# A change to a kernel

A Trainium2 kernel in Tile. Each change is traced through the code before it is run; then its result is given, and at the end why.

## The inputs

From the reference program:

~~~python
D_MODEL = 2048
BATCH = 1
SEQ = 256
DEPTH = 2
DEC_BATCH = 1
DEC_SEQ = 32
PAST_LEN = 256
CHUNK = 64
N_AB_LAYERS = (DEPTH + 1) // 2
N_ATT_LAYERS = DEPTH // 2
RMS_EPS = 1e-6
MIX_WIDTH = D_MODEL
H_RET = 4
DV_RET = MIX_WIDTH // 2 // H_RET
DK_RET = DV_RET
H_GLA = 4
DV_GLA = MIX_WIDTH // 2 // H_GLA
DK_GLA = DV_GLA // 2
GLA_GATE_RANK = 16
GLA_GATE_TAU = 16.0
ROPE_BASE = 10000.0
AB_SPLIT = (H_RET * DK_RET, H_RET * DK_RET, H_RET * DV_RET, H_RET * DV_RET,
            H_GLA * DK_GLA, H_GLA * DK_GLA, H_GLA * DV_GLA, H_GLA * DV_GLA, GLA_GATE_RANK)
AB_IN_WIDTH = 2 * H_RET * DK_RET + 2 * H_RET * DV_RET + 2 * H_GLA * DK_GLA + 2 * H_GLA * DV_GLA + GLA_GATE_RANK
H_ATT = 16
DH_ATT = MIX_WIDTH // H_ATT
LEFT_CHUNKS = 8
MAX_REL = 256
NEG_INF = -1e30
D_FF = 5632
CONV_W = 3
kernel_name = "hybrid_streaming_retention_gla_chunkattn_convffn_step"
~~~

The reference program's inputs, by name, type and shape:

~~~text
x_prompt: float32 [1, 256, 2048]
x_sample: float32 [1, 32, 2048]
state_ret: float32 [1, 1, 4, 256, 256]
state_gla: float32 [1, 1, 4, 128, 256]
cache_attn_k: float32 [1, 1, 256, 16, 128]
cache_attn_v: float32 [1, 1, 256, 16, 128]
state_ffn_conv: float32 [2, 1, 2, 5632]
norm_mix_g: float32 [2, 2048]
w_in_ab: float32 [1, 2048, 7184]
gla_gate_w2: float32 [1, 16, 512]
gla_gate_b: float32 [1, 512]
ret_norm_g: float32 [1, 256]
gla_norm_g: float32 [1, 256]
w_out_ab: float32 [1, 2048, 2048]
w_qkv_att: float32 [1, 2048, 6144]
rel_bias_att: float32 [1, 16, 513]
w_out_att: float32 [1, 2048, 2048]
norm_ffn_g: float32 [2, 2048]
w_ffn_up: float32 [2, 2048, 11264]
ffn_conv_w: float32 [2, 3, 5632]
ffn_conv_b: float32 [2, 5632]
w_ffn_down: float32 [2, 5632, 2048]
norm_final_g: float32 [2048]
~~~

## The kernel

This version passes the check below.

~~~python
import numpy as np
import concourse.bass as bass
from concourse import mybir
F32 = mybir.dt.float32
F32R = mybir.dt.float32r
U32 = mybir.dt.uint32
AF = mybir.ActivationFunctionType
ALU = mybir.AluOpType
PSUM = bass.MemoryType.PSUM
P = 128
D = 2048
KD = D // P
TP = 256
TS = 32
T = TP + TS
FF = 5632
NF = FF // P
HALF = NF // 2
EPS = 1e-6
H_RET = 4
H_GLA = 4
H_ATT = 16
RANK = 16
N_FIRST = 2
WCH = 8
LEVELS = (128, 64, 32, 16, 8, 4, 2)
RELW = 2 * 256 + 1 + TS
NEG = -1e30
GRP = P // TS
KEPT = 2 * GRP
QUARTER = [slice(i * TS, (i + 1) * TS) for i in range(GRP)]
QA, KA, VA, GA, QB, KB, VB, GB = 0, 8, 16, 24, 32, 36, 40, 48
class Trunk:
    def __init__(self, tc, a, ctx):
        self.tc, self.nc, self.a = tc, tc.nc, a
        pool = lambda name, bufs, **kw: ctx.enter_context(tc.tile_pool(name=name, bufs=bufs, **kw))
        self.cp = pool("const", 1)
        self.wp = pool("wts", 4)
        self.sp = pool("small", 2)
        self.acc_ps = pool("acc", 4, space=PSUM)
        self.mm_ps = pool("mm", 4, space=PSUM)
    def const(self, name, shape, dt=F32, src=None, eng=None):
        t = self.cp.tile(shape, dt, name=name, tag=name)
        if src is not None:
            (eng or self.nc.gpsimd).dma_start(t, src)
        return t
    def weights(self, src, n, lo=False):
        nc = self.nc
        w = self.wp.tile([P, WCH, P], F32, name="w", tag="w", bufs=4)[:, :n, :]
        h = self.wp.tile([P, WCH, P], F32R, name="wh", tag="wh", bufs=3)[:, :n, :]
        l = self.wp.tile([P, WCH, P], F32R, name="wl", tag="wl", bufs=3)[:, :n, :]
        nc.sync.dma_start(w, src)
        nc.scalar.copy(h, w)
        nc.vector.tensor_tensor(l, w, h.bitcast(F32), op=ALU.subtract)
        return h, l
    def project(self, src, xh, xl, nk, k0=0, chunks=None, part=None, ps=None):
        if ps is None:
            ps = self.acc_ps.tile([P, 512], F32, name="acc", tag="acc")[:, :T]
        chunks = chunks or range(0, nk, WCH)
        for c in chunks if part is None else chunks[part : part + 1]:
            n = min(WCH, nk - c)
            h, l = self.weights(src[:, k0 + c : k0 + c + n, :], n)
            for j in range(n):
                first, last = c == chunks[0] and j == 0, c == chunks[-1] and j == n - 1
                self.passes(ps, h[:, j, :], l[:, j, :], xh[c + j], xl[c + j], first, last)
        return ps
    def input_product(self, w):
        return self.project(w, self.xh, self.xl, KD)
    def passes(self, ps, h, l, xh, xl, first, last):
        nc = self.nc
        nc.tensor.matmul(ps, lhsT=h, rhs=xh, start=first, stop=False)
        nc.tensor.matmul(ps, lhsT=h, rhs=xl, start=False, stop=False)
        nc.tensor.matmul(ps, lhsT=l, rhs=xh, start=False, stop=last)
    def first_products(self, src, xw, lo_h):
        nc = self.nc
        ps = [self.acc_ps.tile([P, 512], F32, name="acc", tag="acc")[:, :T] for _ in range(N_FIRST + 1)]
        cuts = (0, 1, 2, 4, 6, 8, 10, 12, 14, 16)
        for _ in range(10):
            nc.tensor.matmul(self.mm()[:, :P], lhsT=self.ones, rhs=self.ones, start=True, stop=True)
        for c, (i, j) in enumerate(zip(cuts, cuts[1:])):
            n = j - i
            nc.sync.dma_start(xw[:, i:j, :], src[:, i:j, :])
            w = xw[:, i:j, T : T + N_FIRST * P].rearrange("p k (o m) -> p k o m", o=N_FIRST)
            wlo = xw[:, i:j, T + N_FIRST * P :]
            lo = lo_h[:, i:j, :]
            tile = lambda tag: self.wp.tile([P, WCH, P], F32R, name=tag, tag=tag, bufs=3)[
                :, : N_FIRST * n, :
            ].rearrange("p (k o) m -> p k o m", o=N_FIRST)
            h, l = tile("wh"), tile("wl")
            for k in range(i, j):
                self.gain_in(k, 0)
                if k == i:
                    if c:
                        nc.scalar.copy(h, w)
                    else:
                        nc.vector.tensor_copy(h, w)
                    nc.vector.tensor_tensor(l, w, h.bitcast(F32), op=ALU.subtract)
                    nc.gpsimd.tensor_copy(lo[:, :, :RANK], wlo)
                    nc.gpsimd.tensor_tensor(
                        lo[:, :, RANK : 2 * RANK], wlo, lo[:, :, :RANK].bitcast(F32), op=ALU.subtract
                    )
                first, last = k == 0, k == KD - 1
                at = k - i
                for o in range(N_FIRST):
                    nc.tensor.matmul(ps[o], lhsT=h[:, at, o, :], rhs=self.xh[k], start=first, stop=False)
                for o in range(N_FIRST):
                    nc.tensor.matmul(ps[o], lhsT=h[:, at, o, :], rhs=self.xl[k], start=False, stop=False)
                for o in range(N_FIRST):
                    nc.tensor.matmul(ps[o], lhsT=l[:, at, o, :], rhs=self.xh[k], start=False, stop=last)
                nc.tensor.matmul(ps[-1], lhsT=lo[:, at, :], rhs=self.xh[k], start=first, stop=False)
                nc.tensor.matmul(ps[-1], lhsT=lo[:, at, :], rhs=self.xl[k], start=False, stop=last)
            if j == 12:
                self.first_square(xw[:, :, :T], 0)
        return ps
    def first_squares(self, x):
        nc = self.nc
        for c in range(4, KD, 4):
            self.first_square(x, c)
            nc.vector.tensor_tensor(x[:, 0:4, :], x[:, 0:4, :], x[:, c : c + 4, :], op=ALU.add)
        nc.vector.tensor_tensor(x[:, 0:2, :], x[:, 0:2, :], x[:, 2:4, :], op=ALU.add)
        nc.vector.tensor_tensor(x[:, 0, :], x[:, 0, :], x[:, 1, :], op=ALU.add)
        self.ssq = x[:, 0, :]
    def first_square(self, x, c):
        self.nc.scalar.activation(x[:, c : c + 4, :], x[:, c : c + 4, :], AF.Square)
    def mm(self):
        return self.mm_ps.tile([P, 512], F32, name="mm", tag="mm")
    def split(self, h, l, v):
        self.nc.scalar.copy(h, v)
        self.nc.vector.tensor_tensor(l, v, h.bitcast(F32), op=ALU.subtract)
    def rsqrt(self, out, ms_ps, inv_n, p=P, n=T, tag="rs"):
        nc = self.nc
        v = self.sp.tile([p, n], F32, name="rv", tag=tag + "v", bufs=1)
        s = self.sp.tile([p, n], F32, name="rsq", tag=tag + "s", bufs=1)
        y = self.sp.tile([p, n], F32, name="ry", tag=tag + "y", bufs=1)
        nc.vector.tensor_scalar(v, ms_ps, inv_n, EPS, op0=ALU.mult, op1=ALU.add)
        nc.scalar.activation(s, v, AF.Sqrt)
        nc.vector.reciprocal(y, s)
        nc.vector.tensor_tensor(s, y, y, op=ALU.mult)
        nc.vector.scalar_tensor_tensor(s, s, -0.5, v, op0=ALU.mult, op1=ALU.mult)
        nc.vector.scalar_tensor_tensor(out, s, 1.5, y, op0=ALU.add, op1=ALU.mult)
    def norm_in(self, k, n):
        self.gain_in(k, n)
        self.square_in(k)
    def gain_in(self, k, n):
        nc = self.nc
        g = self.gains[:, n, k : k + 1]
        nc.scalar.activation(self.xh[k], self.x[k], AF.Copy, scale=g)
        nc.vector.scalar_tensor_tensor(
            self.xl[k], self.x[k], g, self.xh[k].bitcast(F32), op0=ALU.mult, op1=ALU.subtract
        )
    def square_in(self, k, apart=False):
        nc = self.nc
        if apart:
            self.sq_last = self.sp.tile([P, T], F32, name="sql", tag="sq", bufs=2)
            nc.scalar.activation(self.sq_last, self.x[k], AF.Square)
        elif k == 0:
            self.ssq = self.sp.tile([P, T], F32, name="ssq", tag="ssq", bufs=2)
            nc.scalar.activation(self.ssq, self.x[k], AF.Square)
        else:
            sq = self.sp.tile([P, T], F32, name="sq", tag="sq", bufs=2)
            nc.scalar.activation(sq, self.x[k], AF.Square)
            nc.vector.tensor_tensor(self.ssq, self.ssq, sq, op=ALU.add)
    def norm_stat(self):
        self.nc.scalar.copy(self.R, self.norm_spread(self.norm_sums()))
    def norm_sums(self):
        nc = self.nc
        m = T // 3
        ps = self.mm()
        parts = [self.ssq] + ([self.sq_last] if self.sq_last is not None else [])
        for t in range(3):
            for i, x in enumerate(parts):
                nc.tensor.matmul(
                    ps[:m, t : t + 1], lhsT=x[:, t * m : (t + 1) * m], rhs=self.ones[:, :1],
                    start=i == 0, stop=i == len(parts) - 1,
                )
        r = self.sp.tile([m, 3], F32, name="rn", tag="rn", bufs=1)
        self.rsqrt(r, ps[:m, :3], 1.0 / D, m, 3, "rn")
        d = self.sp.tile([m, 3, m], F32, name="rd", tag="rd", bufs=1)
        nc.vector.tensor_tensor(
            d,
            self.ident[:m, None, :m].to_broadcast([m, 3, m]),
            r[:, :, None].to_broadcast([m, 3, m]),
            op=ALU.mult,
        )
        return d
    def norm_spread(self, d):
        nc = self.nc
        m = T // 3
        ps = self.mm()[:, :T]
        for t in range(3):
            nc.tensor.matmul(
                ps[:, t * m : (t + 1) * m], lhsT=self.ones[:m, :], rhs=d[:, t, :], start=True, stop=True
            )
        return ps
    def run(self, ctx):
        nc, a = self.nc, self.a
        self.xh = [self.const(f"xh{k}", [P, T], F32R) for k in range(KD)]
        self.xl = [self.const(f"xl{k}", [P, T], F32R) for k in range(KD)]
        self.bh_all = self.const("bh", [P, KD, T], F32R)
        self.bl_all = self.const("bl", [P, KD, T], F32R)
        self.bh = [self.bh_all[:, k, :] for k in range(KD)]
        self.bl = [self.bl_all[:, k, :] for k in range(KD)]
        self.R = self.const("R", [P, T])
        self.ones = self.const("ones", [P, P])
        nc.vector.memset(self.ones, 1.0)
        self.gains = self.const("gains", [P, 5, KD], F32, a["gains"], nc.scalar)
        self.sq_last = None
        with self.tc.tile_pool(name="in", bufs=1) as pool:
            sums = self.start(pool)
        with self.tc.tile_pool(name="ab", bufs=1) as pool:
            self.ab_mixer(pool, *sums)
        with self.tc.tile_pool(name="x", bufs=1) as xp:
            x = xp.tile([P, KD * T + 24], F32, name="x", tag="x")[:, : KD * T].rearrange("p (k t) -> p k t", t=T)
            self.x = [x[:, k, :] for k in range(KD)]
            for k in range(0, KD, 4):
                nc.sync.dma_start(x[:, k : k + 4, :], a["xT"][:, k : k + 4, :])
            self.out_proj(a["w_out_ab"], 1, (WCH, 0))
            with self.tc.tile_pool(name="f0", bufs=2) as pool:
                self.ffn(pool, 0, 2, x)
            with self.tc.tile_pool(name="c", bufs=2) as pool:
                self.chain(
                    self.att_heads(pool), 3,
                    lambda: self.out_start(a["w_out_att"], (0, WCH), 2),
                )
            self.out_proj(a["w_out_att"], 3, (0, WCH))
            with self.tc.tile_pool(name="f1", bufs=2) as pool:
                self.ffn(pool, 1, 4, x)
    def chain(self, heads, front, tail):
        for _ in range(front):
            next(heads[0])
        for h, n in zip(heads, heads[1:] + [None]):
            for i in range(front):
                if n is not None:
                    next(n)
                elif i == 0:
                    tail()
                next(h, None)
    def out_start(self, w, chunks, n):
        self.started = [self.project(w[m], self.bh, self.bl, KD, chunks=chunks, part=0) for m in range(n)]
    def start(self, pool):
        nc, a = self.nc, self.a
        w = a["w_in"]
        nc.scalar.activation(self.R[:, :1], self.ones[:, :1], AF.Sqrt)
        xw = self._one(pool, "xw", [P, KD, T + N_FIRST * P + RANK])
        x_in = xw[:, :, :T]
        self.x = [x_in[:, k, :] for k in range(KD)]
        lo_h = self._one(pool, "lo_h", [P, KD, P], None, F32R)
        nc.gpsimd.memset(lo_h.bitcast(F32)[:, :, 2 * RANK :], 0.0)
        k0, q0, lo_ps = self.first_products(a["x_first"], xw, lo_h)
        self.ident = self.const("ident", [P, P], F32, a["ident"], nc.sync)
        v0 = self.input_product(w[VB])
        self.first_squares(x_in)
        d = self.norm_sums()
        v1 = self.mm()[:, :T]
        second = lambda part: self.project(w[VB + 1], self.xh, self.xl, KD, chunks=(0, WCH), part=part, ps=v1)
        second(0)
        nc.scalar.copy(self.R, self.norm_spread(d))
        return k0, q0, v0, lo_ps, second
    def out_proj(self, w, n, chunks):
        for m in range(KD):
            if m < len(self.started):
                ps = self.project(w[m], self.bh, self.bl, KD, chunks=chunks, part=1, ps=self.started[m])
            else:
                ps = self.project(w[m], self.bh, self.bl, KD, chunks=chunks)
            self.nc.vector.tensor_tensor(self.x[m], self.x[m], ps, op=ALU.add)
            self.norm_in(m, n)
        self.norm_stat()
    def ffn(self, pool, layer, n, x_all):
        nc, a = self.nc, self.a
        bh = self.bh + [self._one(pool, f"bh{k}", [P, T], None, F32R) for k in range(KD, HALF)]
        bl = self.bl + [self._one(pool, f"bl{k}", [P, T], None, F32R) for k in range(KD, HALF)]
        convp = self._one(pool, "convp", [P, NF, 4], a["convp"][:, layer])
        hist = self._one(pool, "hist", [P, NF, 2], a["hist"][:, layer])
        conv_out = self._one(pool, "conv_out", [P, NF, 4])
        gps = [self._one(pool, f"gp{i}", [P, T + 4]) for i in range(3)]
        for gp in gps:
            nc.gpsimd.memset(gp[:, 0:2], 0.0)
        up, down = a["w_ffn_up"][layer], a["w_ffn_down"][layer]
        last = layer == 1
        for half in range(2):
            for fl in range(HALF):
                f = half * HALF + fl
                g = self.input_product(up[f])
                u = self.input_product(up[NF + f])
                gp = gps[f % 3]
                nc.gpsimd.tensor_copy(gp[:, TP + 2 : TP + 4], hist[:, f, :])
                nc.vector.tensor_tensor(gp[:, 2 : TP + 2], g[:, :TP], self.R[:, :TP], op=ALU.mult)
                nc.vector.tensor_tensor(gp[:, TP + 4 :], g[:, TP:], self.R[:, TP:], op=ALU.mult)
                nc.gpsimd.tensor_copy(conv_out[:, f, 0:2], gp[:, TP : TP + 2])
                nc.gpsimd.tensor_copy(conv_out[:, f, 2:4], gp[:, T + 2 : T + 4])
                cw = convp[:, f, :]
                W = T + 2
                gc = pool.tile([P, W], F32, name="gc", tag="gc")
                nc.vector.tensor_scalar(gc, gp[:, 0:W], cw[:, 0:1], cw[:, 3:4], op0=ALU.mult, op1=ALU.add)
                for w in (1, 2):
                    nc.vector.scalar_tensor_tensor(
                        gc, gp[:, w : w + W], cw[:, w : w + 1], gc, op0=ALU.mult, op1=ALU.add
                    )
                s = pool.tile([P, W], F32, name="sg", tag="sg")
                nc.scalar.activation(s, gc, AF.Silu)
                v = pool.tile([P, T], F32, name="v", tag="v")
                nc.vector.tensor_tensor(v, u, self.R, op=ALU.mult)
                nc.vector.tensor_tensor(v[:, :TP], v[:, :TP], s[:, :TP], op=ALU.mult)
                nc.vector.tensor_tensor(v[:, TP:], v[:, TP:], s[:, TP + 2 :], op=ALU.mult)
                self.split(bh[fl], bl[fl], v)
            if last and half == 1:
                nc.scalar.activation(self.R[:, :1], self.R[:, :1], AF.Sqrt)
            if half == 1:
                nc.gpsimd.dma_start(a["conv_out"][:, layer], conv_out)
            for m in range(KD):
                ps = self.project(down[m], bh, bl, HALF, half * HALF)
                nc.vector.tensor_tensor(self.x[m], self.x[m], ps, op=ALU.add)
                if half == 1:
                    if last:
                        self.square_in(m, m == KD - 1)
                        nc.scalar.activation(self.x[m], self.x[m], AF.Copy, scale=self.gains[:, n, m : m + 1])
                    else:
                        self.norm_in(m, n)
        if not last:
            self.norm_stat()
            return
        R = self.norm_spread(self.norm_sums())
        y = pool.tile([P, KD, T], F32, name="y", tag="y", bufs=1)
        cuts = (0, 1, 4, 8, 12, 16)
        for i, j in zip(cuts, cuts[1:]):
            nc.vector.tensor_tensor(
                y[:, i:j, :], x_all[:, i:j, :], R[:, None, :].to_broadcast([P, j - i, T]), op=ALU.mult
            )
            nc.sync.dma_start(a["yT"][:, i:j, :], y[:, i:j, :])
    def parted(self, pool, ps, name, sample, scale=None, bufs=None):
        nc = self.nc
        z = pool.tile([P, TP], F32, name=name, tag=name, bufs=bufs)
        for out, c in ((z, slice(0, TP)), (sample, slice(TP, T))):
            if scale is None:
                nc.vector.tensor_tensor(out, ps[:, c], self.R[:, c], op=ALU.mult)
            else:
                nc.vector.scalar_tensor_tensor(out, ps[:, c], scale, self.R[:, c], op0=ALU.mult, op1=ALU.mult)
        return z
    def gate(self, pool, w, i, sample):
        return self.parted(pool, self.input_product(w), f"gz{i}", sample, bufs=1)
    def head_out(self, pool, o, gates, hd, g):
        nc = self.nc
        sq = pool.tile([P, TP], F32, name="hsq", tag="hsq", bufs=1)
        sq2 = pool.tile([P, TP], F32, name="hsq2", tag="hsq2", bufs=1)
        nc.scalar.activation(sq, o[0], AF.Square)
        nc.scalar.activation(sq2, o[1], AF.Square)
        nc.vector.tensor_tensor(sq, sq, sq2, op=ALU.add)
        ps = self.mm()[:, :TP]
        nc.tensor.matmul(ps, lhsT=self.ones, rhs=sq, start=True, stop=True)
        rstd = pool.tile([P, TP], F32, name="hr", tag="hr", bufs=2)
        self.rsqrt(rstd, ps, 1.0 / 256, P, TP)
        for i in range(2):
            z = gates[i]
            nc.scalar.activation(z, z, AF.Silu)
            on = pool.tile([P, TP], F32, name="on", tag="on", bufs=2)
            nc.vector.scalar_tensor_tensor(on, o[i], g[:, i : i + 1], rstd, op0=ALU.mult, op1=ALU.mult)
            nc.vector.tensor_tensor(on, on, z, op=ALU.mult)
            self.split(self.bh[2 * hd + i][:, :TP], self.bl[2 * hd + i][:, :TP], on)
    def to_tokens(self, pool, feats, name, width, scale=None, bufs=1):
        nc = self.nc
        out = pool.tile([P, 2, width], F32, name=name, tag=name, bufs=bufs)
        for t in range(2):
            ps = self.mm()
            for i, f in enumerate(feats):
                nc.tensor.transpose(ps[:, i * P : (i + 1) * P], f[:, t * P : (t + 1) * P], self.ident)
            if scale is None:
                nc.scalar.copy(out[:, t, :], ps[:, :width])
            else:
                nc.vector.tensor_scalar(out[:, t, :], ps[:, :width], scale[:, t : t + 1], None, op0=ALU.mult)
        return out
    def sample_tokens(self, pool, x, n, name, scale=None):
        nc = self.nc
        ps = self.mm()[:, : n * P]
        for i in range(n):
            nc.tensor.transpose(ps[:, i * P : (i + 1) * P], x[:, i * P : (i + 1) * P], self.ident)
        out = pool.tile([P, n * P], F32, name=name, tag=name, bufs=1)
        if scale is None:
            nc.scalar.copy(out, ps)
        else:
            nc.vector.tensor_scalar(out, ps, scale, None, op0=ALU.mult)
        return out
    def sample_sum(self, pool, own, vt, qs, st):
        nc = self.nc
        po = self.mm()[:, :256]
        nc.tensor.matmul(po, lhsT=own, rhs=vt, start=True, stop=False, skip_group_check=True)
        n = qs.shape[1]
        for j in range(n):
            for c, s in zip(QUARTER, st):
                nc.tensor.matmul(
                    po[c], lhsT=qs[:, j, c], rhs=s[:, j * 256 : (j + 1) * 256], start=False, stop=j == n - 1, skip_group_check=True
                )
        o = pool.tile([P, 256], F32, name="os", tag="os", bufs=1)
        ms = pool.tile([P, 1], F32, name="oms", tag="oms", bufs=1)
        nc.scalar.activation(o, po, AF.Square, accum_out=ms)
        self.rsqrt(ms, ms, 1.0 / 256, P, 1, "rt")
        nc.vector.tensor_scalar(o, po, ms, None, op0=ALU.mult)
        return o
    def sample_out(self, pool, o, z, g, first):
        nc = self.nc
        ps = self.mm()[:, :256]
        for i in range(2):
            nc.tensor.transpose(ps[:, i * P : (i + 1) * P], o[:, i * P : (i + 1) * P], self.ident)
        z = z.rearrange("p i h t -> p i (h t)")
        nc.scalar.activation(z, z, AF.Silu)
        for i in range(2):
            on = pool.tile([P, P], F32, name="ons", tag="ons", bufs=2)
            nc.vector.scalar_tensor_tensor(
                on, ps[:, i * P : (i + 1) * P], g[:, i : i + 1], z[:, i, :], op0=ALU.mult, op1=ALU.mult
            )
            heads = slice(first + i, first + 2 * GRP, 2)
            self.split(
                self.bh_all[:, heads, TP:], self.bl_all[:, heads, TP:], on.rearrange("p (h t) -> p h t", h=GRP)
            )
    def reversed(self, ps, prompt, sample):
        nc = self.nc
        nc.vector.tensor_tensor(prompt[:, ::-1], ps[:, :TP], self.R[:, :TP], op=ALU.mult)
        nc.vector.tensor_tensor(sample[:, ::-1], ps[:, TP:], self.R[:, TP:], op=ALU.mult)
    def scaled(self, pool, ps, name, scale=None, bufs=None):
        nc = self.nc
        z = pool.tile([P, T], F32, name=name, tag=name, bufs=bufs)
        if scale is None:
            nc.vector.tensor_tensor(z, ps, self.R, op=ALU.mult)
        else:
            nc.vector.scalar_tensor_tensor(z, ps, scale, self.R, op0=ALU.mult, op1=ALU.mult)
        return z
    def ab_mixer(self, pool, k0, q0, v0, lo_ps, second):
        nc, a = self.nc, self.a
        w = a["w_in"]
        one = lambda name, shape, src=None, dt=F32: self._one(pool, name, shape, src, dt)
        sums = one("sums", [P, H_GLA, T])
        keep = pool.tile([P, T], F32, name="keep", tag="rx", bufs=2)
        nc.gpsimd.memset(keep, 1.0)
        for t in (0, P, TP):
            nc.gpsimd.memset(keep[:, t : t + 1], 0.0)
        masks = one("masks", [P, 7, 64], a["masks"], U32)
        eyem = self.ident.bitcast(U32)
        w2 = pool.tile([P, 512], F32, name="w2", tag="rst", bufs=GRP)[: 2 * RANK + 1]
        nc.gpsimd.dma_start(w2, a["w2"])
        lo = pool.tile([P, T], F32, name="lo", tag="rx", bufs=2)[: 2 * RANK + 1]
        nc.vector.memset(lo, 1.0)
        nc.vector.tensor_tensor(lo[: 2 * RANK], lo_ps[: 2 * RANK], self.R[: 2 * RANK], op=ALU.mult)
        hg = one("hg", [P, 2, 2], a["hg"])
        def gates():
            for h in range(H_GLA):
                ps = self.mm()[:, :T]
                nc.tensor.matmul(ps, lhsT=w2[:, h * P : (h + 1) * P], rhs=lo, start=True, stop=True)
                x = pool.tile([P, T], F32, name="sp", tag="rx", bufs=2)
                nc.scalar.activation(x, ps, AF.Softplus, scale=-1.0)
                nc.vector.tensor_tensor_scan(sums[:, h, :], keep, x, 0.0, op0=ALU.mult, op1=ALU.subtract)
        bd = one("bd", [P, GRP], a["bd"])
        four = lambda name, n: one(name, [P, n, GRP, TS])
        g4 = {x: four(f"g{x}4", n) for x, n in (("k", 1), ("q", 1), ("v", 2), ("z", 2))}
        r4 = {x: four(f"r{x}4", 2) for x in "kqvz"}
        gst, rst = [], []
        gla_sample = self.gla_sample(pool, g4, gst, sums, bd, hg[:, 1, :])
        ret_sample = self.ret_sample(pool, r4, rst, hg[:, 0, :])
        late = {}
        def ret(hd):
            if hd == 0:
                late["cos"], late["sin"] = one("cosR", [P, T], a["cos"]), one("sinR", [P, T], a["sin"])
                for t in late.values():
                    nc.gpsimd.tensor_tensor(t, t, self.R, op=ALU.mult)
                late["kdec"] = one("kdec", [P, H_RET, 2], a["kdec"])
            aside = {0: gla_sample, H_RET - 1: ret_sample}.get(hd, iter(()))
            yield from self.ret_head(pool, hd, w, late["cos"], late["sin"], late["kdec"], hg, r4, rst, aside)
        heads = [
            self.gla_head(pool, hd, w, sums, masks, eyem, hg, g4, gst, (k0, q0, v0, gates, second) if hd == 0 else None)
            for hd in range(H_GLA)
        ] + [ret(hd) for hd in range(H_RET)]
        self.chain(heads, 2, lambda: self.out_start(a["w_out_ab"], (WCH, 0), 3))
    def _one(self, pool, name, shape, src=None, dt=F32):
        t = pool.tile(shape, dt, name=name, tag=name, bufs=1)
        if src is not None:
            self.nc.gpsimd.dma_start(t, src)
        return t
    def gla_head(self, pool, hd, w, sums, masks, eyem, hg, s4, sts, first):
        nc, a = self.nc, self.a
        k = first[0] if first else self.input_product(w[KB + hd])
        k = self.parted(pool, k, "k0", s4["k"][:, 0, hd, :])
        q = first[1] if first else self.input_product(w[QB + hd])
        q = self.parted(pool, q, "q0", s4["q"][:, 0, hd, :], P**-0.5)
        yield
        v = first[2] if first else self.input_product(w[VB + 2 * hd])
        v = [self.parted(pool, v, "v0", s4["v"][:, 0, hd, :])]
        if first:
            first[3]()
        v1 = first[4](1) if first else self.input_product(w[VB + 2 * hd + 1])
        v.append(self.parted(pool, v1, "v1", s4["v"][:, 1, hd, :]))
        gate = lambda i: self.gate(pool, w[GB + 2 * hd + i], i, s4["z"][:, i, hd, :])
        z = [gate(0)] if first else []
        st = pool.tile([P, 256], F32, name="gst", tag="gst", bufs=GRP)
        nc.gpsimd.dma_start(st, a["state_gla"][hd])
        sts.append(st)
        E = pool.tile([P, 9, TP], F32, name="E", tag="E", bufs=1)
        b = sums[:, hd, :TP]
        for i, l in enumerate(LEVELS):
            self.to_middle(E[:, i, :], b, l)
            if i == 1:
                self.decay(E[:, 0:2, :], E[:, 0:2, :])
        self.decay(E[:, 2:7, :], E[:, 2:7, :])
        self.decay(E[:, 7, P:], b[:, P:])
        for out, n, end in ((E[:, 7, :P], 0, P), (E[:, 8, P:], P, TP)):
            nc.vector.tensor_tensor(out, b[:, end - 1 : end].to_broadcast([P, P]), b[:, n:end], op=ALU.subtract)
            self.decay(out, out)
        z.append(gate(len(z)))
        vt = self.to_tokens(pool, v, "vt", 256, bufs=2)
        pT = [pool.tile([P, TP - t * P], F32, name=f"pT{t}", tag=f"pT{t}") for t in range(2)]
        for x in pT:
            nc.gpsimd.memset(x[:, :P], 0.0)
        sc = [self.mm(), self.mm()]
        for i, l in enumerate(LEVELS):
            qk = pool.tile([P, TP], F32, name="qk", tag="qk", bufs=3)
            self.decayed(qk, k, q, E[:, i, :], l)
            for t in range(2):
                x = qk[:, t * P : (t + 1) * P]
                rhs = _halves(x, l)[:, :, 1, :]
                nc.tensor.matmul(sc[t][:, i * 64 : (i + 1) * 64], lhsT=x, rhs=rhs, start=True, stop=True)
        for t in range(2):
            for i, l in enumerate(LEVELS):
                self.merge(pT[t][:, :P], masks[:, i, :], sc[t][:, i * 64 : (i + 1) * 64], l)
        qk = pool.tile([P, TP], F32, name="qk", tag="qk", bufs=3)
        nc.vector.tensor_tensor(qk[:, :P], k[:, :P], E[:, 7, :P], op=ALU.mult)
        nc.vector.tensor_tensor(qk[:, P:], q[:, P:], E[:, 7, P:], op=ALU.mult)
        ps = self.mm()[:, : 3 * P]
        nc.tensor.matmul(ps[:, :P], lhsT=qk[:, :P], rhs=qk[:, P:], start=True, stop=True)
        for t in range(2):
            c = slice(t * P, (t + 1) * P)
            nc.tensor.matmul(ps[:, P + t * P : 2 * P + t * P], lhsT=k[:, c], rhs=q[:, c], start=True, stop=True)
        nc.scalar.copy(pT[0][:, P:], ps[:, :P])
        for t in range(2):
            nc.vector.copy_predicated(pT[t][:, :P], eyem, ps[:, P + t * P : 2 * P + t * P])
        if not first:
            z.append(gate(1))
        o = self.prompt_sum(pool, vt, (pT[0], pT[1][:, :P]))
        kf = pool.tile([P, TP], F32, name="kf", tag="kf", bufs=1)
        nc.vector.tensor_scalar(kf[:, :P], qk[:, :P], E[:, 7, TP - 1 : TP], None, op0=ALU.mult)
        nc.vector.tensor_tensor(kf[:, P:], k[:, P:], E[:, 8, P:], op=ALU.mult)
        kft = self.to_tokens(pool, [kf], "kt", P)
        ps = self.mm()[:, :256]
        for t in range(2):
            nc.tensor.matmul(ps, lhsT=kft[:, t, :], rhs=vt[:, t, :], start=t == 0, stop=t == 1)
        so = pool.tile([P, 256], F32, name="so", tag="so", bufs=1)
        nc.scalar.copy(so, ps)
        nc.gpsimd.dma_start(a["gla_out"][hd, :, 0, :], so)
        yield
        self.head_out(pool, o, z, 4 + hd, hg[:, 1, :])
    def to_middle(self, out, b, l):
        n = b.shape[-1]
        x, e = _halves(b, l), _halves(out, l)
        mid = x[:, :, 0, l // 2 - 1 : l // 2].to_broadcast([P, n // l, l // 2])
        self.nc.vector.tensor_tensor(e[:, :, 0, :], mid, x[:, :, 0, :], op=ALU.subtract)
        self.nc.vector.tensor_tensor(e[:, :, 1, :], x[:, :, 1, :], mid, op=ALU.subtract)
    def decay(self, out, x):
        self.nc.scalar.activation(out, x, AF.Exp, scale=1.0 / 16.0)
    def decayed(self, out, k, q, e, l):
        for s, src in ((0, k), (1, q)):
            self.nc.vector.tensor_tensor(
                _halves(out, l)[:, :, s, :], _halves(src, l)[:, :, s, :], _halves(e, l)[:, :, s, :], op=ALU.mult
            )
    def merge(self, out, mask, scores, l):
        blocks = lambda x: x.rearrange("p (b h) -> p b h", h=l // 2)
        self.nc.vector.copy_predicated(_halves(out, l)[:, :, 1, :], blocks(mask), blocks(scores))
    def prompt_sum(self, pool, vt, pT):
        nc = self.nc
        o = []
        for i in range(2):
            c = slice(i * P, (i + 1) * P)
            po = self.mm()[:, :TP]
            nc.tensor.matmul(po, lhsT=vt[:, 0, c], rhs=pT[0], start=True, stop=False)
            nc.tensor.matmul(po[:, P:], lhsT=vt[:, 1, c], rhs=pT[1], start=False, stop=True)
            ob = pool.tile([P, TP], F32, name=f"o{i}", tag=f"o{i}", bufs=2)
            nc.scalar.copy(ob, po)
            o.append(ob)
        return o
    def gla_sample(self, pool, s4, st, sums, bd, g):
        nc, a = self.nc, self.a
        masks = self._one(pool, "masks4", [P, 5 * 16 + TS], a["masks4"], U32)
        k, q = [s4[x].rearrange("p o h t -> p (o h t)") for x in "kq"]
        levels = LEVELS[2:]
        E = pool.tile([P, 9 * TP], F32, name="E", tag="E", bufs=1).rearrange("p (l t) -> p l t", t=P)
        b, qk, kf, qs = E[:, 7, :], E[:, 8:13, :], E[:, 13, :], E[:, 14:15, :]
        each = lambda x: x.rearrange("p (h t) -> p h t", h=GRP)
        nc.vector.tensor_copy(each(b), sums[:, :, TP:])
        for i, l in enumerate(levels):
            self.to_middle(E[:, i, :], b, l)
        nc.vector.tensor_tensor(
            each(E[:, 6, :]), each(b)[:, :, TS - 1 :].to_broadcast([P, GRP, TS]), each(b), op=ALU.subtract
        )
        self.decay(E[:, 0:5, :], E[:, 0:5, :])
        self.decay(E[:, 5, :], b)
        self.decay(E[:, 6, :], E[:, 6, :])
        yield
        for i, l in enumerate(levels):
            self.decayed(qk[:, i, :], k, q, E[:, i, :], l)
        nc.vector.tensor_tensor(qs[:, 0, :], q, E[:, 5, :], op=ALU.mult)
        nc.vector.tensor_tensor(kf, k, E[:, 6, :], op=ALU.mult)
        yield
        sc = self.mm()[:, : 5 * 16 + TS]
        for i, l in enumerate(levels):
            for c in QUARTER:
                x = qk[:, i, c]
                nc.tensor.matmul(
                    sc[c, i * 16 : (i + 1) * 16], lhsT=x, rhs=_halves(x, l)[:, :, 1, :], start=True, stop=True
                )
        for c in QUARTER:
            nc.tensor.matmul(sc[c, 5 * 16 :], lhsT=k[:, c], rhs=q[:, c], start=True, stop=True)
        vt = self.sample_tokens(pool, s4["v"].rearrange("p i h t -> p (i h t)"), 2, "vt4")
        kt = self.sample_tokens(pool, kf, 1, "kt4")
        pS = pool.tile([P, TS], F32, name="pS4", tag="pS4", bufs=1)
        nc.gpsimd.memset(pS, 0.0)
        for i, l in enumerate(levels):
            at = slice(i * 16, (i + 1) * 16)
            self.merge(pS, masks[:, at], sc[:, at], l)
        nc.vector.copy_predicated(pS, masks[:, 5 * 16 :], sc[:, 5 * 16 :])
        own = pool.tile([P, GRP, TS], F32, name="own4", tag="own4", bufs=1)
        nc.vector.tensor_tensor(
            own,
            pS[:, None, :].to_broadcast([P, GRP, TS]),
            bd[:, :, None].to_broadcast([P, GRP, TS]),
            op=ALU.mult,
        )
        yield
        o = self.sample_sum(pool, own.rearrange("p h t -> p (h t)"), vt, qs, st)
        ps = [self.mm()[:, :256] for _ in range(GRP)]
        for h, c in enumerate(QUARTER):
            nc.tensor.matmul(ps[h], lhsT=kt[c, :], rhs=vt[c, :], start=True, stop=True)
        for h in range(GRP):
            last = E[:, 5, (h + 1) * TS - 1 : (h + 1) * TS]
            nc.vector.scalar_tensor_tensor(st[h], st[h], last, ps[h], op0=ALU.mult, op1=ALU.add)
            nc.gpsimd.dma_start(a["gla_out"][h, :, 1, :], st[h])
        yield
        self.sample_out(pool, o, s4["z"], g, 2 * H_RET)
    def ret_head(self, pool, hd, w, cosR, sinR, kdec, hg, s4, sts, aside):
        nc, a = self.nc, self.a
        dec = pool.tile([P, 384], F32, name="dec", tag="dec")
        nc.gpsimd.dma_start(dec, a["dec"][hd])
        st = pool.tile([P, 2, 256], F32, name="rst", tag="rst", bufs=GRP)
        nc.gpsimd.dma_start(st, a["state_ret"][hd])
        sts.append(st.rearrange("p j v -> p (j v)"))
        def rope(base, name):
            z = [self.input_product(w[base + 2 * hd + i]) for i in range(2)]
            out = [pool.tile([P, TP], F32, name=f"{name}{i}", tag=f"{name}{i}") for i in range(2)]
            for i, op in ((0, ALU.subtract), (1, ALU.add)):
                x, y = [pool.tile([P, T], F32, name="rx", tag="rx", bufs=2) for _ in range(2)]
                nc.vector.tensor_tensor(x, z[i], cosR, op=ALU.mult)
                nc.vector.tensor_tensor(y, z[1 - i], sinR, op=ALU.mult)
                nc.vector.tensor_tensor(out[i], x[:, :TP], y[:, :TP], op=op)
                nc.vector.tensor_tensor(s4[name][:, i, hd, :], x[:, TP:], y[:, TP:], op=op)
            return out
        k = rope(KA, "k")
        if hd == 0:
            next(aside, None)
        q = rope(QA, "q")
        if hd == 0:
            next(aside, None)
        yield
        v = [
            self.parted(pool, self.input_product(w[VA + 2 * hd + i]), f"v{i}", s4["v"][:, i, hd, :])
            for i in range(2)
        ]
        kt = self.to_tokens(pool, k, "kt", 256, kdec[:, hd, :])
        ps = self.mm()[:, : 3 * P]
        for i in range(2):
            nc.tensor.matmul(ps[:, :TP], lhsT=k[i][:, :P], rhs=q[i], start=i == 0, stop=i == 1)
        for i in range(2):
            nc.tensor.matmul(ps[:, TP:], lhsT=k[i][:, P:], rhs=q[i][:, P:], start=i == 0, stop=i == 1)
        pT = pool.tile([P, 3 * P], F32, name="pT0", tag="pT0")
        nc.vector.tensor_tensor(pT, ps, dec, op=ALU.mult)
        next(aside, None)
        gate = lambda i: self.gate(pool, w[GA + 2 * hd + i], i, s4["z"][:, i, hd, :])
        z = [gate(0)]
        vt = self.to_tokens(pool, v, "vt", 256, bufs=2)
        next(aside, None)
        z.append(gate(1))
        o = self.prompt_sum(pool, vt, (pT[:, :TP], pT[:, TP:]))
        next(aside, None)
        so = pool.tile([P, 2, 256], F32, name="so", tag="so", bufs=1)
        for i in range(2):
            c = slice(i * P, (i + 1) * P)
            ps = self.mm()[:, :256]
            for t in range(2):
                nc.tensor.matmul(ps, lhsT=kt[:, t, c], rhs=vt[:, t, :], start=t == 0, stop=t == 1)
            nc.scalar.copy(so[:, i, :], ps)
        nc.gpsimd.dma_start(a["ret_out"][hd, :, 0], so)
        yield
        self.head_out(pool, o, z, hd, hg[:, 0, :])
        next(aside, None)
    def ret_sample(self, pool, s4, st, g):
        nc, a = self.nc, self.a
        qdec = self._one(pool, "qdec", [P, P], a["qdec"])
        dec = self._one(pool, "dec4", [P, P], a["dec4"])
        kdec = self._one(pool, "kdec4", [P, 1], a["kdec4"])
        k, q, v = [s4[x].rearrange("p i h t -> p i (h t)") for x in "kqv"]
        qs = pool.tile([P, 2, P], F32, name="qs4", tag="qsr", bufs=1)
        nc.vector.tensor_tensor(qs, q, qdec[:, None, :].to_broadcast([P, 2, P]), op=ALU.mult)
        sc = self.mm()[:, :TS]
        for j in range(2):
            for c in QUARTER:
                nc.tensor.matmul(
                    sc[c], lhsT=k[:, j, c], rhs=q[:, j, c], start=j == 0, stop=j == 1, skip_group_check=True
                )
        own = pool.tile([P, GRP, TS], F32, name="own4", tag="own4", bufs=1)
        nc.vector.tensor_tensor(
            own, sc[:, None, :].to_broadcast([P, GRP, TS]), dec.rearrange("p (h t) -> p h t", h=GRP), op=ALU.mult
        )
        flat = lambda x: x.rearrange("p i n -> p (i n)")
        kt = self.sample_tokens(pool, flat(k), 2, "ktr", kdec)
        vt = self.sample_tokens(pool, flat(v), 2, "vt4")
        yield
        o = self.sample_sum(pool, own.rearrange("p h t -> p (h t)"), vt, qs, st)
        yield
        ps = [self.mm() for _ in range(GRP)]
        for j in range(2):
            for h, c in enumerate(QUARTER):
                nc.tensor.matmul(
                    ps[h][:, j * 256 : (j + 1) * 256], lhsT=kt[c, j * P : (j + 1) * P], rhs=vt[c, :],
                    start=True, stop=True,
                )
        for h in range(GRP):
            decay = float(np.float32(np.exp(TS * np.log1p(-(2.0 ** (-5.0 - h))))))
            nc.vector.scalar_tensor_tensor(st[h], st[h], decay, ps[h], op0=ALU.mult, op1=ALU.add)
            nc.gpsimd.dma_start(a["ret_out"][h, :, 1], st[h].rearrange("p (j v) -> p j v", j=2))
        yield
        self.sample_out(pool, o, s4["z"], g, 0)
    def att_heads(self, pool):
        bd = self._one(pool, "bd", [P, GRP], self.a["bd"])
        heads = []
        for g in range(H_ATT // GRP):
            v4 = []
            kept = []
            for i in range(GRP):
                last = self.att_sample(pool, g, kept, v4, bd) if i == GRP - 1 else iter(())
                heads.append(self.att_head(pool, g * GRP + i, kept, v4, last))
        return heads
    def att_head(self, pool, hd, kept, v4, sample):
        nc, a = self.nc, self.a
        w = a["w_qkv"]
        scale = P**-0.5
        X = mybir.AxisListType.X
        k = pool.tile([P, T + TP], F32, name="ak", tag="ak", bufs=KEPT)
        vc = pool.tile([P, 2, P], F32, name="vc", tag="vc", bufs=KEPT)
        nc.gpsimd.dma_start(k[:, T:], a["cache_k"][hd])
        nc.gpsimd.dma_start(vc, a["cache_v"][hd])
        bias = pool.tile([P, TP], F32, name="bias", tag="bias")
        rel = a["rel"]
        nc.gpsimd.dma_start(bias, bass.AP(rel.tensor, rel.offset + hd * RELW + 256 - 127, [[1, P], [1, TP]]))
        nc.gpsimd.memset(bias[:64, :64], NEG)
        q = self.scaled(pool, self.input_product(w[hd]), "aq", scale, bufs=KEPT)
        self.reversed(self.input_product(w[16 + hd]), k[:, :TP], k[:, TP:T])
        nc.gpsimd.dma_start(a["k_out"][hd], k[:, :T])
        kept.append((q, k, vc))
        yield
        if not v4:
            v4.append(pool.tile([P, GRP, TS], F32, name="av4", tag="av4"))
        v = pool.tile([P, TP], F32, name="av", tag="av")
        self.reversed(self.input_product(w[32 + hd]), v, v4[0][:, hd % GRP, :])
        nc.gpsimd.dma_start(a["v_out"][hd], v)
        yield
        ps = self.mm()
        nc.tensor.matmul(ps[:, :P], lhsT=q[:, :P], rhs=k[:, P:TP], start=True, stop=True)
        nc.tensor.matmul(ps[:, P:384], lhsT=q[:, P:TP], rhs=k[:, :TP], start=True, stop=True)
        vt = pool.tile([P, 2, P], F32, name="avt", tag="avt")
        pv = self.mm()
        nc.tensor.transpose(pv[:, :P], v[:, :P], self.ident)
        nc.tensor.transpose(pv[:, P:TP], v[:, P:], self.ident)
        nc.scalar.copy(vt, pv[:, :TP].rearrange("p (t d) -> p t d", t=2))
        s = pool.tile([P, 384], F32, name="as", tag="as")
        mx = pool.tile([P, 2], F32, name="mx", tag="mx")
        sm = pool.tile([P, 2], F32, name="sm", tag="sm")
        nc.vector.tensor_tensor(s[:, :P], ps[:, :P], bias[:, :P], op=ALU.add)
        nc.vector.tensor_tensor(s[:, P:], ps[:, P:384], bias, op=ALU.add)
        parts = ((s[:, :P], 0), (s[:, P:], 1))
        for x, i in parts:
            nc.vector.tensor_reduce(mx[:, i : i + 1], x, axis=X, op=ALU.max, negate=True)
        for x, i in parts:
            nc.scalar.activation(x, x, AF.Exp, bias=mx[:, i : i + 1], accum_out=sm[:, i : i + 1])
        nc.vector.reciprocal(sm, sm)
        for x, i in parts:
            nc.vector.tensor_scalar(x, x, sm[:, i : i + 1], None, op0=ALU.mult)
        next(sample, None)
        yield
        p0 = pool.tile([P, TP], F32, name="ap0", tag="ap0")
        p1 = pool.tile([P, P], F32, name="ap1", tag="ap1")
        ps = self.mm()
        nc.tensor.transpose(ps[:, :P], s[:, :P], self.ident)
        nc.tensor.transpose(ps[:, P:TP], s[:, TP:384], self.ident)
        nc.tensor.transpose(ps[:, TP:384], s[:, P:TP], self.ident)
        nc.scalar.copy(p0, ps[:, :TP])
        nc.scalar.copy(p1, ps[:, TP:384])
        next(sample, None)
        yield
        po = self.mm()[:, :TP]
        nc.tensor.matmul(po, lhsT=vt[:, 1, :], rhs=p0, start=True, stop=False)
        nc.tensor.matmul(po[:, P:], lhsT=vt[:, 0, :], rhs=p1, start=False, stop=True)
        self.split(self.bh[hd][:, :TP], self.bl[hd][:, :TP], po)
        next(sample, None)
        yield
        next(sample, None)
    def att_sample(self, pool, g, kept, v4, bd):
        nc, a = self.nc, self.a
        quarter = [slice(i * TS, (i + 1) * TS) for i in range(GRP)]
        bias = pool.tile([P, T], F32, name="bias_s", tag="bias_s")
        rel = a["rel"]
        at = rel.offset + g * GRP * RELW + 256 - 31
        nc.gpsimd.dma_start(bias, bass.AP(rel.tensor, at, [[RELW, GRP], [1, TS], [1, T]]))
        nc.gpsimd.dma_start(a["v_out_s"][g], v4[0])
        ps = self.mm()[:, :T]
        for c, (q, k, _) in zip(quarter, kept):
            nc.tensor.matmul(ps[c], lhsT=q[:, TP:], rhs=k[:, TP:], start=True, stop=True)
        pv = self.mm()[:, :P]
        nc.tensor.transpose(pv, v4[0].rearrange("p h t -> p (h t)"), self.ident)
        vt = pool.tile([P, P], F32, name="avt4", tag="avt4")
        nc.scalar.copy(vt, pv)
        s = pool.tile([P, T], F32, name="as4", tag="as4")
        own = pool.tile([P, GRP, TS], F32, name="own4", tag="own4")
        mx = pool.tile([P, 1], F32, name="mx4", tag="mx4")
        sm = pool.tile([P, 1], F32, name="sm4", tag="sm4")
        nc.vector.tensor_tensor(s, ps, bias, op=ALU.add)
        nc.vector.tensor_reduce(mx, s, axis=mybir.AxisListType.X, op=ALU.max, negate=True)
        nc.scalar.activation(s, s, AF.Exp, bias=mx, accum_out=sm)
        nc.vector.tensor_tensor(
            own,
            s[:, None, :TS].to_broadcast([P, GRP, TS]),
            bd[:, :, None].to_broadcast([P, GRP, TS]),
            op=ALU.mult,
        )
        nc.vector.reciprocal(sm, sm)
        yield
        ps = self.mm()
        nc.tensor.transpose(ps[:, :P], own.rearrange("p h t -> p (h t)"), self.ident)
        for i in range(2):
            nc.tensor.transpose(ps[:, (i + 1) * P : (i + 2) * P], s[:, TS + i * P : TS + (i + 1) * P], self.ident)
        pT = pool.tile([P, 3, P], F32, name="ap4", tag="ap4")
        nc.scalar.copy(pT, ps[:, :384].rearrange("p (t q) -> p t q", t=3))
        yield
        po = self.mm()[:, :P]
        nc.tensor.matmul(po, lhsT=pT[:, 0, :], rhs=vt, start=True, stop=False, skip_group_check=True)
        for i in range(2):
            for c, (_, _, vc) in zip(quarter, kept):
                nc.tensor.matmul(
                    po[c], lhsT=pT[:, 1 + i, c], rhs=vc[:, i, :], start=False, stop=i == 1, skip_group_check=True
                )
        o = pool.tile([P, P], F32, name="ao4", tag="ao4")
        nc.vector.tensor_scalar(o, po, sm, None, op0=ALU.mult)
        yield
        ps = self.mm()[:, :P]
        nc.tensor.transpose(ps, o, self.ident)
        heads = slice(g * GRP, (g + 1) * GRP)
        self.split(
            self.bh_all[:, heads, TP:], self.bl_all[:, heads, TP:], ps.rearrange("p (h t) -> p h t", h=GRP)
        )
def _halves(x, l):
    return x.rearrange("p (b two h) -> p b two h", two=2, h=l // 2)
def _tiles(w):
    k, m = w.shape
    return np.ascontiguousarray(w.reshape(k // P, P, m // P, P).transpose(2, 1, 0, 3))
def _cols(v):
    v = v.reshape(*v.shape[:-1], v.shape[-1] // P, P)
    return np.moveaxis(v, -1, 0)
def _constants():
    f32 = np.float32
    half = 128
    inv = (10000.0 ** (-(np.arange(half, dtype=f32) / f32(half)).astype(np.float64))).astype(f32)
    pos = np.arange(T, dtype=f32)
    ang = (inv[:, None] * pos[None, :]).astype(f32).astype(np.float64)
    c = {"cos": np.cos(ang).astype(f32), "sin": np.sin(ang).astype(f32)}
    c["ident"] = np.eye(P, dtype=f32)
    c["bd"] = np.repeat(np.eye(GRP, dtype=f32), TS, axis=0)
    s, t = np.arange(P)[:, None], np.arange(P)[None, :]
    masks = np.zeros((P, 7, 64), np.uint32)
    for i, l in enumerate(LEVELS):
        mid = t // l * l + l // 2
        behind = t >= mid
        m = (s // l == t // l) & (s < mid) & behind
        masks[:, i] = m[:, behind[0]]
    c["masks"] = masks
    small = [masks[:TS, 2 + i, : TS // 2] for i in range(5)] + [np.eye(TS, dtype=np.uint32)]
    c["masks4"] = np.tile(np.concatenate(small, axis=1), (GRP, 1))
    lg = np.log1p(-(2.0 ** (-5.0 - np.arange(H_RET))))
    dec = np.zeros((H_RET, P, 384))
    dec4 = np.zeros((GRP, TS, GRP, TS))
    kdec = np.zeros((P, H_RET, 2))
    kdec4 = np.zeros((GRP, TS))
    qdec = np.zeros((P, H_RET, TS))
    decays = lambda diff, h: np.where(diff >= 0, np.exp(np.maximum(diff, 0) * lg[h]), 0.0) / 16
    j, ts = np.arange(P)[:, None], np.arange(TS)
    for h in range(H_RET):
        dec[h, :, :TP] = decays(np.arange(TP)[None, :] - j, h)
        dec[h, :, TP:] = decays(np.arange(P)[None, :] - j, h)
        dec4[h, :, h, :] = decays(ts[None, :] - ts[:, None], h)
        kdec[:, h, 0] = np.exp((TP - 1 - np.arange(P)) * lg[h]) / 16
        kdec[:, h, 1] = np.exp((P - 1 - np.arange(P)) * lg[h]) / 16
        kdec4[h] = np.exp((TS - 1 - ts) * lg[h]) / 16
        qdec[:, h, :] = np.exp((ts + 1.0) * lg[h])
    c["dec"], c["kdec"] = dec.astype(f32), kdec.astype(f32)
    c["dec4"], c["kdec4"] = dec4.reshape(P, P).astype(f32), kdec4.reshape(P, 1).astype(f32)
    c["qdec"] = qdec.reshape(P, P).astype(f32)
    return c
_OUTS = {
    "yT": (P, KD, T),
    "ret_out": (H_RET, P, 2, 2, 256),
    "gla_out": (H_GLA, P, 2, 256),
    "k_out": (H_ATT, P, T),
    "v_out": (H_ATT, P, TP),
    "v_out_s": (H_ATT // GRP, P, GRP, TS),
    "conv_out": (P, 2, NF, 4),
}
def kernel(**inputs):
    from contextlib import ExitStack
    import concourse.bacc as bacc
    import concourse.tile as tile
    from concourse.bass_utils import run_bass_kernel_spmd
    x = {k: np.asarray(v) for k, v in inputs.items()}
    arr = dict(_constants())
    xt = np.concatenate([x["x_prompt"][0], x["x_sample"][0]], axis=0)
    arr["xT"] = xt.T.reshape(KD, P, T).transpose(1, 0, 2)
    g = np.stack(
        [x["norm_mix_g"][0], x["norm_ffn_g"][0], x["norm_mix_g"][1], x["norm_ffn_g"][1], x["norm_final_g"]]
    )
    arr["gains"] = _cols(g)
    arr["w_in"] = _tiles(x["w_in_ab"][0][:, : 56 * P])
    w_lo = x["w_in_ab"][0][:, 56 * P :].reshape(KD, P, RANK).transpose(1, 0, 2)
    arr["x_first"] = np.concatenate([arr["xT"], arr["w_in"][KB], arr["w_in"][QB], w_lo], axis=2)
    arr["w_out_ab"] = _tiles(x["w_out_ab"][0])
    arr["w_qkv"] = _tiles(x["w_qkv_att"][0])
    arr["w_out_att"] = _tiles(x["w_out_att"][0])
    arr["w_ffn_up"] = np.stack([_tiles(w) for w in x["w_ffn_up"]])
    arr["w_ffn_down"] = np.stack([_tiles(w) for w in x["w_ffn_down"]])
    arr["w2"] = np.concatenate([x["gla_gate_w2"][0], x["gla_gate_w2"][0], x["gla_gate_b"]], axis=0)
    arr["hg"] = _cols(np.concatenate([x["ret_norm_g"], x["gla_norm_g"]], axis=0))
    cp = np.concatenate([x["ffn_conv_w"], x["ffn_conv_b"][:, None]], axis=1)
    arr["convp"] = _cols(cp).transpose(0, 1, 3, 2)
    arr["hist"] = _cols(x["state_ffn_conv"][:, 0]).transpose(0, 1, 3, 2)
    arr["state_ret"] = x["state_ret"][0, 0].reshape(H_RET, 2, P, 256).transpose(0, 2, 1, 3)
    arr["state_gla"] = x["state_gla"][0, 0]
    arr["cache_k"] = x["cache_attn_k"][0, 0, ::-1].transpose(1, 2, 0)
    arr["cache_v"] = x["cache_attn_v"][0, 0, ::-1].reshape(2, P, H_ATT, P).transpose(2, 1, 0, 3)
    rel = x["rel_bias_att"][0]
    arr["rel"] = np.concatenate([rel, np.repeat(rel[:, -1:], TS, axis=1)], axis=1)
    arr = {k: np.ascontiguousarray(v) for k, v in arr.items()}
    nc = bacc.Bacc("TRN2", target_bir_lowering=False, num_devices=1)
    aps = {
        k: nc.dram_tensor(f"in_{k}", v.shape, mybir.dt.from_np(v.dtype), kind="ExternalInput").ap()
        for k, v in arr.items()
    }
    for k, s in _OUTS.items():
        aps[k] = nc.dram_tensor(f"out_{k}", s, F32, kind="ExternalOutput").ap()
    with tile.TileContext(nc) as tc, ExitStack() as ctx:
        Trunk(tc, aps, ctx).run(ctx)
    r = run_bass_kernel_spmd(nc, [{f"in_{k}": v for k, v in arr.items()}], core_ids=[0])
    o = {k: np.asarray(r.results[0][f"out_{k}"]) for k in _OUTS}
    y = o["yT"].transpose(2, 1, 0).reshape(T, D)
    ret = o["ret_out"].transpose(2, 0, 3, 1, 4).reshape(2, 1, 1, H_RET, 256, 256)
    gla = o["gla_out"].transpose(2, 0, 1, 3).reshape(2, 1, 1, H_GLA, P, 256)
    kk = o["k_out"].transpose(2, 0, 1)[None, None]
    kp, ks = kk[:, :, :TP][:, :, ::-1], kk[:, :, TP:][:, :, ::-1]
    vp = o["v_out"][:, :, ::-1].transpose(2, 0, 1)[None, None]
    vs = o["v_out_s"][..., ::-1].transpose(3, 0, 2, 1).reshape(1, 1, TS, H_ATT, P)
    cv = o["conv_out"].reshape(P, 2, NF, 2, 2).transpose(3, 1, 4, 2, 0).reshape(2, 2, 1, 2, FF)
    out = (
        y[None, :TP], y[None, TP:], ret[0], gla[0], kp, vp, cv[0],
        ret[1], gla[1], ks, vs, cv[1],
    )
    return tuple(np.ascontiguousarray(z) for z in out)
~~~

## The check

Each version is built for the chip and then run in the instruction-level simulator with its race detector on. The run must end, and the outputs must be finite and agree with the reference within bounds. A version can fail by a data race, a semaphore race, a deadlock, NaN or inf, wrong values, a read of memory that it has not written, or a refusal by the build. The simulator fills memory that was never written with NaN and refuses most reads of bytes that still belong to an earlier tile. Tile gives a tile its slot at its first write; tiles of one tag take their slots in the order in which the code first writes them, while other ready work may be reordered; a deadlock over slots is found when the kernel is built.

## Change 1, to the kernel above

~~~diff
--- before.py
+++ after.py
@@ -440,11 +440,11 @@
         nc.vector.memset(lo, 1.0)
         nc.vector.tensor_tensor(lo[: 2 * RANK], lo_ps[: 2 * RANK], self.R[: 2 * RANK], op=ALU.mult)
         hg = one("hg", [P, 2, 2], a["hg"])
-        def gates():
-            for h in range(H_GLA):
+        def gates(heads):
+            for h in heads:
                 ps = self.mm()[:, :T]
                 nc.tensor.matmul(ps, lhsT=w2[:, h * P : (h + 1) * P], rhs=lo, start=True, stop=True)
-                x = pool.tile([P, T], F32, name="sp", tag="rx", bufs=2)
+                x = pool.tile([P, T], F32, name="sp", tag="sp", bufs=2)
                 nc.scalar.activation(x, ps, AF.Softplus, scale=-1.0)
                 nc.vector.tensor_tensor_scan(sums[:, h, :], keep, x, 0.0, op0=ALU.mult, op1=ALU.subtract)
         bd = one("bd", [P, GRP], a["bd"])
@@ -483,7 +483,7 @@
         v = first[2] if first else self.input_product(w[VB + 2 * hd])
         v = [self.parted(pool, v, "v0", s4["v"][:, 0, hd, :])]
         if first:
-            first[3]()
+            first[3]([0])
         v1 = first[4](1) if first else self.input_product(w[VB + 2 * hd + 1])
         v.append(self.parted(pool, v1, "v1", s4["v"][:, 1, hd, :]))
         gate = lambda i: self.gate(pool, w[GB + 2 * hd + i], i, s4["z"][:, i, hd, :])
@@ -529,7 +529,9 @@
         nc.scalar.copy(pT[0][:, P:], ps[:, :P])
         for t in range(2):
             nc.vector.copy_predicated(pT[t][:, :P], eyem, ps[:, P + t * P : 2 * P + t * P])
-        if not first:
+        if first:
+            first[3](range(1, H_GLA))
+        else:
             z.append(gate(1))
         o = self.prompt_sum(pool, vt, (pT[0], pT[1][:, :P]))
         kf = pool.tile([P, TP], F32, name="kf", tag="kf", bufs=1)
~~~

### Trace

1. The hunks, in order.
- Hunk 1: `gates` takes a list of heads. Its scratch `x` leaves tag `rx` (2 slots) for a new tag `sp` (2 slots of [128, 288] fp32).
- Hunk 2: `gla_head` 0 calls `first[3]([0])` between the two v parts, touching one `mm` bank and `sums[:, 0, :]`.
- Hunk 3: after the diagonal `copy_predicated`, head 0 calls `first[3](range(1, H_GLA))`, touching three `mm` tiles and `sums[:, 1..3, :]`. Other heads still call `gate(1)`.

2. Space. The growth is 2 × 1152 = 2304 bytes per partition. Outside the ab pool:
- const: 4 × 18432 + 1152 + 512 + 320 + 512 = 76224.
- wts: 16384 + 12288 + 12288 = 40960.
- small: 3 × 1024 + 2 × 2304 + 1152 + seven 32-byte tiles = 9056.
- Sum: 126240.

3. The ab pool before the change:
- sums 4608, rx 2304, masks 1792, rst 8192, hg and bd 64, g4 and r4 7168: 24128.
- k0, q0, v0, v1, gz0, gz1 6144, gst 4096, E 9216, vt 4096, pT0 and pT1 2048: 49728.
- qk 3072, o0 and o1 4096, kf 1024, kt 2048, so 2048, hsq/hsq2/hr/on 6144: 68160.
- masks4 448, vt4 1024, kt4 512, pS4 128, own4 512, os and oms 1056, ons 1024: 72864.
- cosR, sinR and kdec 2336, dec 1536, k1 and q1 2048, qdec, dec4 and kdec4 1056, qsr and ktr 2048: 81888.

With `sp` it is 84192, and the total is 210432. The Trainium skill's SBUF page gives 224 KiB active less 16 KiB of descriptor scratch, about 208 KiB. That leaves about 2,400 bytes. The `in` pool has closed by then. It fits, though not loosely.

4. Slots of `rx`. `keep` is written first, `lo` second; both now live until head 3's scan and matmul. Does anything of tag `rx` get its first write in between? The next user is `rope` in `ret_head`, reached only after the four gla heads. `chain(heads, 2, ...)` advances gla 0 twice before gla 1 starts, and the second advance ends at the yield after `so`, past the new call. Both slots are therefore released before ret 0 asks for them.

5. Slots of `sp`. Trip h=0: matmul to `ps`, Softplus to slot 0, scan reads `keep` and slot 0. Trips 1, 2, 3 take slots 1, 0, 1. Each scratch is freed by its own scan, which needs only `keep`, `x` and the `sums` tile. Formerly `x` could enter only when `lo` was released after four matmuls; that dependence is gone, not tightened.

6. PSUM. At h=0 the bank `v1` is open: `second(0)` wrote half its chunks and `first[4](1)` finishes it. One further `mm` tile is needed, and 4 exist. Could the start of the gate product clear bits of `v1`? Each `mm` tile is one 2 KiB bank, so the zero region stays in another bank. At the later call `v1` was already read by `parted`. The two `sc` tiles are freed by `merge`, the 3P-wide `ps` by the scalar copy and the two predicated copies. Three gate tiles then pass through freed banks, and none waits on later work.

7. Does rebinding `ps` or `x` inside `gates` disturb `gla_head`? They are locals of the closure. The caller's `ps` has had its last read at `copy_predicated`, and its `qk`, still needed by `kf`, is untouched.

8. Who writes `sums` before each read? Head 0 reads `b = sums[:, 0, :TP]` after `first[3]([0])`. Head 1's `b = sums[:, 1, :TP]` lies after its first yield, and that whole generator begins after gla 0's second yield. `gla_sample` copies `sums[:, :, TP:]` only at `next(aside)` in ret 0. Every head is written by then: 0, then 1, 2, 3 from `range(1, 4)`.

9. `w2` holds one of four `rst` slots until the matmul of h=3. The four `rst` states begin in ret 0 onward, and the fourth needs `w2` gone; its last reader is inside gla 0. No cycle appears.

10. Gate lists. Head 0 has `z = [gate(0)]`, then `z.append(gate(len(z)))`, giving indices 0 and 1; the `else` adds nothing to it. Other heads get `gate(0)` and `gate(1)`. Lengths stay 2.

11. Engines and values. The operands are those of the old code: PE into PSUM, ScalarE reading PSUM, VectorE scan in SBUF. Softplus now falls after Exp calls, which costs table loads; the ScalarE page says the compiler back end inserts a load before an activation that needs one. The arithmetic is unchanged.

12. Weighing. No fault was found. The riskiest new access is the late read of `keep`, `lo` and `w2` for heads 1 to 3, closed by the chain order that finishes `first[3](range(1, H_GLA))` before any `rope` or `rst` write. The remaining doubt is the space margin of about 2,400 bytes. The forecast is a pass.

Verdict before the run: it passes the check (chance of passing: 92 in 100).

### Result

The version passed the check. It also gave the right result on a Trainium2 chip.

## Why change 1 passed

A near version deadlocked:

~~~text
DeadlockException: Deadlock detected!
Tile pT0_1211 (needed by I-1213, InstMemset from kernel.py::509) is waiting for a slot of tag 'pT0' (without tag= or offset=, a tile's tag is its name) of pool 'ab' (bufs=1); all of that tag's slots are held by pT0_723.
Tile pT1_1212 (needed by I-1214, InstMemset from kernel.py::509) is waiting for a slot of tag 'pT1' (without tag= or offset=, a tile's tag is its name) of pool 'ab' (bufs=1); all of that tag's slots are held by pT1_724.
Tile sp_526 (needed by I-527, InstActivation from kernel.py::448) is waiting for a slot of tag 'rx' of pool 'ab' (bufs=2); all of that tag's slots are held by keep_491, lo_500.
[cut]
~~~

From that version to this one:

~~~diff
--- before.py
+++ after.py
@@ -445,5 +445,5 @@
                 ps = self.mm()[:, :T]
                 nc.tensor.matmul(ps, lhsT=w2[:, h * P : (h + 1) * P], rhs=lo, start=True, stop=True)
-                x = pool.tile([P, T], F32, name="sp", tag="rx", bufs=2)
+                x = pool.tile([P, T], F32, name="sp", tag="sp", bufs=2)
                 nc.scalar.activation(x, ps, AF.Softplus, scale=-1.0)
                 nc.vector.tensor_tensor_scan(sums[:, h, :], keep, x, 0.0, op0=ALU.mult, op1=ALU.subtract)
~~~

The easiest place to break was the scratch of `gates`. `keep` and `lo` fill both slots of `rx`, and `lo` stays live until the last gate matmul.

In the near version the head-0 scratch still had `tag="rx", bufs=2`. The remaining gate matmuls came only at `first[3](range(1, H_GLA))`. Head 0's Softplus thus needed a slot that `lo` would free after head 3's matmul. In the `mm` tag, that matmul's bank comes after the two `sc` tiles. These are freed by `merge`, which needs `E`, hence `sums[:, 0, :]`, hence that same Softplus: a cycle. The message shows its first link: `sp_526` waits for `rx`, held by `keep_491, lo_500`. The `pT0` and `pT1` lines are likely knock-on waits.

`tag="sp", bufs=2` lets Softplus and the scan run while `lo` lives. The deciding rule, slots of a tag being reusable only after release, comes from the stated check and the message; the cycle comes from the code.

In the original kernel the scratch also used `rx`, but all four matmuls stood together. Three could take the banks beside `v1`; the fourth could follow once the already open `v1` was finished and read by `parted`. None depended on `sums`, so `lo` could be released.

The trace in hindsight. The forecast was right. Step 5 decided it: the old wait of `x` on the release of `lo` "is gone, not tightened". No step that carries the verdict was found false. Step 4 is loose where it says `rope` is reached "only after the four gla heads": `chain` runs ret 0's first part before gla 3's last part, but that part is only `head_out`, which touches no `rx` tile, so the conclusion stands. The space sum recounts to 126240 + 84192 = 210432, leaving about 2,400 bytes, and the pass settles that doubt, as it does those about `w2` and the banks. Step 12 ranked the late read of `keep`, `lo` and `w2` as riskiest; the near version's run shows the scratch's own tag to be the critical line, which step 5 had covered. No step rested on left-out lines or a guess.

To carry over. When a loop that shares a tag with its own live inputs is split and part of it moved later, check whether an early scratch tile waits for an input whose last read now depends on that scratch's result, PSUM slot order included.
